# A change to a kernel

A Trainium2 kernel in Tile. Each change is traced through the code before it is run; then its result is given, and at the end why.

## The inputs

From the reference program:

~~~python
D_MODEL = 1024
BATCH = 1
SEQ = 256
DEPTH = 1
HEAD_DIM = 64
SB_HEADS = 8
DIL_GROUPS = ((128, 1), (512, 4), (2048, 16))
DIL_HEADS_PER_GROUP = 4
N_DIL_GROUPS = len(DIL_GROUPS)
DIL_HEADS = DIL_HEADS_PER_GROUP * N_DIL_GROUPS
SB_WIDTH = SB_HEADS * HEAD_DIM
DIL_WIDTH = DIL_HEADS * HEAD_DIM
DIL_OUT_WIDTH = DIL_HEADS_PER_GROUP * HEAD_DIM
IN_COLS = 3 * SB_WIDTH + 3 * DIL_WIDTH + 2 * D_MODEL
Q_BLOCK = 128
ROPE_THETA = 10000.0
PEER_HEADS = 8
PEER_NKEYS = 128
PEER_EXPERTS = PEER_NKEYS * PEER_NKEYS
PEER_QDIM = 256
PEER_HALF = PEER_QDIM // 2
PEER_TOPK = 16
PEER_TOKEN_CHUNK = 128
N_MOD = 6
EPS = 1e-6
PLE_DIM = 256
SGU_CHUNK = 128
SGU_GROUPS = 8
SGU_WIDTH = D_MODEL
SGU_GROUP_DIM = SGU_WIDTH // SGU_GROUPS
ATT_HEADS = 16
ATT_WIDTH = ATT_HEADS * HEAD_DIM
MOBA_BLOCK = 256
MOBA_TOPK = 3
Q_CHUNK = 64
REL_BUCKETS = 32
REL_MAX_DIST = 1024
D_FF = 4 * D_MODEL
SPLITS = (SGU_WIDTH, SGU_WIDTH, ATT_WIDTH, ATT_WIDTH, ATT_WIDTH, D_MODEL, D_MODEL)
def setup_inputs(seed=0):
    out = dict(first_inputs(seed))
    for name, value in second_inputs(seed + 1).items():
        if name != "x":
            out[name + "_2"] = value
    return out
def setup_inputs(seed=0):
    import zlib
    import numpy as np
    out = dict(_drawn_inputs(seed))
    spreads = {}
    factors = {'b_ada': 5.446,
     'g_mix': 8.0,
     'g_ffn': 6.124,
     'ln_v_g_2': 4.943,
     'ln_v_b_2': 8.0,
     'norm_ple_g_2': 26.278}
    for name, (base, spread) in spreads.items():
        noise = np.random.default_rng([zlib.crc32(name.encode()), seed]).standard_normal(out[name].shape)
        drawn = base * np.exp(spread * noise) if base else spread * noise
        out[name] = __import__('jax').numpy.asarray(drawn.astype(out[name].dtype))
    for name, factor in factors.items():
        out[name] = (out[name] * factor).astype(out[name].dtype)
    return out
~~~

## The kernel

This version passes the check below. Parts that the changes do not touch are left out, as marked.

~~~python
import math
from contextlib import ExitStack
import numpy as np
import concourse.bass as bass
import concourse.tile as tile
from concourse import mybir
from concourse._compat import with_exitstack
F32 = mybir.dt.float32
F32R = mybir.dt.float32r
F16 = mybir.dt.float16
U32 = mybir.dt.uint32
AF = mybir.ActivationFunctionType
OP = mybir.AluOpType
# ... lines 14 to 16 left out
P = 128
T = 256
D = 1024
KD = D // P
EPS = 1e-6
NEG = -1e30
SET_EXP, SET_LN, SET_GELU = 0, 6, 11
VEC = {n: i for i, n in enumerate(
# ... lines 25 to 34 left out
GROUP = 32
TB = 16
WSCALE = 2.0 ** 14
class Stream:
    def __init__(self, nc, raw, hl, items):
        self.nc, self.raw, self.hl, self.items = nc, raw, hl, items
        self.tiles = {}
# ... lines 42 to 44 left out
        self.lo_pool = 0.0
# ... lines 46 to 50 left out
            t = self.raw.tile([P, 2048], F32, name="wraw")
# ... lines 52 to 54 left out
    def process(self):
        nc = self.nc
        kind, _, fn = self.items[self.nproc]
        t = self.tiles.pop(self.nproc)
        if kind == "w":
# ... lines 60 to 62 left out
            self.lo_acc += self.lo_pool
# ... lines 64 to 73 left out
    def next(self, name):
# ... lines 75 to 77 left out
        assert got == name, (got, name)
        self.taken += 1
        return hi, lo
    def ahead(self, n):
        while len(self.ready) < self.taken + n and self.nproc < len(self.items):
            self.process()
    def until(self, pred):
        while not pred():
            self.process()
@with_exitstack
def block_kernel(ctx: ExitStack, tc: tile.TileContext, A, out, tap=lambda *a: None):
    nc = tc.nc
    ctx.enter_context(tc.manual_schedule())
    const = ctx.enter_context(tc.tile_pool(name="const", bufs=1))
    raw = ctx.enter_context(tc.tile_pool(name="raw", bufs=RAW_BUFS))
    hlp = ctx.enter_context(tc.tile_pool(name="hl", bufs=HL_BUFS))
    psA = ctx.enter_context(tc.tile_pool(name="psA", bufs=2, space=PSUM))
    dram = ctx.enter_context(tc.tile_pool(name="dram", bufs=1, space=DRAM))
    table = [None]
    def act_set(i):
        if table[0] != i:
            nc.scalar.add_instruction(mybir.InstLoadActFuncSet(
                name=nc.get_next_instruction_name(), ins=[], outs=[], act_func_set_id=i))
            table[0] = i
# ... lines 102 to 117 left out
    act_set(SET_EXP)
    nc.scalar.activation(scol, col("c", 0, KD), AF.Tanh, scale=0.5)
    nc.vector.scalar_tensor_tensor(scol, scol, 1.0, col("c", 0, KD), op0=OP.add, op1=OP.mult)
    nc.vector.tensor_scalar(scol, scol, 0.5, None, op0=OP.mult)
    SH1, SC1, GT1, SH2, SC2, GT2 = (i * KD for i in range(6))
    ada_done = [0] * 6
    hpool = ctx.enter_context(tc.tile_pool(name="hpool", bufs=1))
    adap = ExitStack()
    adps = adap.enter_context(tc.tile_pool(name="adps", bufs=1, space=PSUM))
    ap_pool = adap.enter_context(tc.tile_pool(name="adap", bufs=1))
    acc = ap_pool.tile([P, D], F32, name="adacc")
    acc0 = [acc, ap_pool.tile([P, D], F32, name="adacc2")]
    def ada_step(part, kk):
        def fn(t):
            acc = acc0[part % 2]
            for k in (2 * kk, 2 * kk + 1):
                w = t[:, (k % 2) * D:(k % 2 + 1) * D]
                if k == 0:
                    nc.vector.tensor_scalar(acc, w, scol[:, 0:1], None, op0=OP.mult)
                else:
                    nc.vector.scalar_tensor_tensor(acc, w, scol[:, k:k + 1], acc, op0=OP.mult, op1=OP.add)
# ... lines 139 to 144 left out
    def total(part, acc):
        ps = []
        def fn():
# ... lines 148 to 160 left out
            if part == 1:
                nc.vector.tensor_scalar(gsc[:, 0:KD], m, 1.0, None, op0=OP.add)
            if part == 2:
                nc.vector.tensor_scalar(m, m, 0.5, None, op0=OP.mult)
            if part == 4:
                nc.vector.scalar_tensor_tensor(gsc[:, KD:], m, 1.0, col("g_ffn", 0, KD), op0=OP.add, op1=OP.mult)
# ... lines 167 to 170 left out
    def add(name, n):
# ... lines 172 to 175 left out
    add("w_in", 19)
    add("sbo", 2)
    for i in range(19, 23):
        add_at("w_in", i)
    add("dilo", 1)
    add("w_out", 4)
    add("pq", 8)
# ... lines 183 to 189 left out
    add("w_in2", 28)
    add("w_out2", 4)
# ... lines 192 to 196 left out
    add("ple", 1)
    add("gate", 4)
    items = ada[:8]
    rest = ada[8:]
    for i, m in enumerate(mains):
        items.append(m)
        if rest and (i < 4 or i > 11):
            items.append(rest.pop(0))
    ws = Stream(nc, raw, hlp, items)
    spread = dram.tile([16, P, 384], F32, name="spread")
    def rel_table(rp):
        if True:
            rb = rp.tile([32, 16], F32, name="rb")
            nc.gpsimd.dma_start(rb, A["rel"])
            oh = rp.tile([32, 2, 384], F32, name="ohr")
            nc.gpsimd.dma_start(oh, A["ohrel"])
            ps = psA.tile([P, 2, T], F32, name="mm")
            pv = ps.rearrange("p a b -> p (a b)")
            nc.tensor.matmul(pv[:16, 0:384], rb, oh[:, 0, :], start=True, stop=True)
            v = rp.tile([16, 384], F32, name="relv")
            nc.vector.tensor_add(v, pv[:16, 0:384], oh[:16, 1, :])
            relrow = dram.tile([16, 384], F32, name="relrow")
            nc.gpsimd.dma_start(relrow, v)
            return [lambda i=i: nc.gpsimd.dma_start(
                spread[4 * i:4 * i + 4], bass.AP(tensor=relrow.tensor, offset=relrow.offset + 4 * i * 384,
                                                 ap=[[384, 4], [0, P], [1, 384]])) for i in range(4)]
    def mm3(ps, pairs):
        n = len(pairs)
        for i, (lh, ll, rh, rl) in enumerate(pairs):
            nc.tensor.matmul(ps, lh, rh, start=i == 0, stop=False)
            nc.tensor.matmul(ps, lh, rl, start=False, stop=False)
            nc.tensor.matmul(ps, ll, rh, start=False, stop=i == n - 1)
    def mm3k(ps, pairs_of):
        for k in range(KD):
            for j in range(2):
                (lh, ll, rh, rl) = pairs_of(j, k)
# ... lines 233 to 239 stand in the diff
        res = []
        for j in range(0, nt, 2):
            ps = psA.tile([P, 2, T], F32, name="mm")
            if by_k:
                mm3k(ps, lambda jj, k: (hv[:, k, jj * P:(jj + 1) * P], lv[:, k, jj * P:(jj + 1) * P],
# ... lines 245 to 256 stand in the diff
        ps = psA.tile([P, 2, T], F32, name="mm")
        if by_k:
            mm3k(ps, lambda tt, k: (h[0][:, k, tt * P:(tt + 1) * P], h[1][:, k, tt * P:(tt + 1) * P],
# ... lines 260 to 265 stand in the diff
    def accumulate(acc, hi, lo, ah, al, first, last):
        hv, lv = (x.rearrange("p (i d) -> p i d", i=2) for x in (hi, lo))
        for d, i in ([(d, i) for d in range(8) for i in range(2)] if last else
                     [(d, i) for i in range(2) for d in range(8)]):
            ps = acc[d // 2][:, d % 2, :]
            c = slice(d * P, (d + 1) * P)
            nc.tensor.matmul(ps, hv[:, i, c], ah[:, i, :], start=first and i == 0 and d % 2 == 0, stop=False,
                             skip_group_check=True)
            nc.tensor.matmul(ps, hv[:, i, c], al[:, i, :], start=False, stop=False, skip_group_check=True)
            nc.tensor.matmul(ps, lv[:, i, c], ah[:, i, :], start=False, stop=last and i == 1, skip_group_check=True)
    def split(pool, src, shape, tag, bufs=None):
        kw = {} if bufs is None else {"bufs": bufs}
        hi = pool.tile(shape, F32R, name=tag + "h", **kw)
        lo = pool.tile(shape, F32R, name=tag + "l", **kw)
        nc.scalar.copy(hi, src)
        nc.vector.tensor_sub(lo, src, hi)
        return hi, lo
    def open_pool(name, bufs, **kw):
        return tc.tile_pool(name=name, bufs=bufs, reuse_waits="tile", **kw)
    def squares(pool, src, scale=None):
        sq = pool.tile([P, 2, T], F32, name="sq")
        if scale is None:
            nc.scalar.activation(sq, src, AF.Square)
        else:
            for j in range(2):
                nc.scalar.activation(sq[:, j, :], src[:, j, :], AF.Square, scale=scale[:, j:j + 1])
        return sq
    def ssum2(ps, a, b, first, last):
        for j in range(2):
            nc.tensor.matmul(ps[:, 0, :], ones, a[:, j, :], start=first and j == 0, stop=last and j == 1,
                             skip_group_check=True)
            nc.tensor.matmul(ps[:, 1, :], ones, b[:, j, :], start=False, stop=last and j == 1, skip_group_check=True)
    def ssum(ps, sq, first, last):
        for j in range(2):
            nc.tensor.matmul(ps, ones, sq[:, j, :], start=first and j == 0, stop=last and j == 1)
    rv = const.tile([P, 2, T], F32, name="rv")
    rA, rB = rv[:, 0, :], rv[:, 1, :]
    def rsqrt(pool, v, r):
        act_set(SET_LN)
        y = pool.tile([P, T], F32, name="ny")
        nc.scalar.activation(y, v, AF.Ln)
        nc.scalar.activation(y, y, AF.Exp, scale=-0.5)
        t = pool.tile([P, T], F32, name="nt")
        nc.vector.tensor_mul(t, y, y)
        nc.vector.tensor_mul(t, t, v)
        nc.vector.tensor_scalar(t, t, -0.5, 1.5, op0=OP.mult, op1=OP.add)
        nc.vector.tensor_mul(r, y, t)
    def rstd(pool, ps, r):
        v = pool.tile([P, T], F32, name="nv")
        nc.vector.tensor_scalar(v, ps, 1.0 / D, EPS, op0=OP.mult, op1=OP.add)
        rsqrt(pool, v, r)
    def new_h():
        return hpool.tile([P, KD, T], F32R, name="hh"), hpool.tile([P, KD, T], F32R, name="hlo")
    def scaled(h, k, src, g):
        nc.scalar.activation(h[0][:, k, :], src[:, k, :], AF.Identity, scale=g[:, k:k + 1])
        nc.vector.scalar_tensor_tensor(h[1][:, k, :], src[:, k, :], g[:, k:k + 1], h[0][:, k, :],
                                       op0=OP.mult, op1=OP.subtract)
    def block1():
        es = ExitStack()
        with open_pool("np", 1) as np_, open_pool("psN", 1, space=PSUM) as psN, \
                open_pool("npq", 2) as nq:
            ps = psN.tile([P, T], F32, name="ssq")
            for j in range(0, KD, 2):
                ssum(ps, squares(nq, xT[:, j:j + 2, :]), j == 0, j == KD - 2)
            rstd(np_, ps, rA)
            xn = np_.tile([P, KD, T], F32, name="xn")
            for k in range(KD):
                nc.vector.scalar_tensor_tensor(xn[:, k, :], xT[:, k, :], col("g_mix", k), rA, op0=OP.mult, op1=OP.mult)
            while ws.nproc < 8:
                ws.process()
            while later:
                for f in list(later):
                    f()
            ws.lo_pool = 1.0
            ws.ahead(1)
            ws.lo_pool = 0.0
            h = new_h()
            for k in range(KD + 1):
                if k < KD:
                    nc.vector.tensor_scalar(xn[:, k, :], xn[:, k, :], gsc[:, k:k + 1], modc[:, SH1 + k:SH1 + k + 1],
                                            op0=OP.mult, op1=OP.add)
# ... lines 347 to 349 left out
        b1 = es.enter_context(open_pool("b1", 1))
        ac = es.enter_context(open_pool("b1c", 2))
# ... lines 352 to 366 left out
        def rope(dst, ps):
            t = ac.tile([P, 2, 2, T], F32, name="dsT")
# ... lines 369 to 374 left out
        pz = pes.enter_context(tc.tile_pool(name="pz", bufs=2, space=PSUM))
        pf = pes.enter_context(tc.tile_pool(name="pf", bufs=1, space=PSUM))
# ... lines 377 to 381 left out
        def sb_z(i):
# ... lines 383 to 386 left out
            lL = ac.tile([P, 2, 384], F32, name="ds")
# ... lines 388 to 391 left out
            nc.vector.scalar_tensor_tensor(L, z, 0.0, l, op0=OP.max, op1=OP.add)
# ... lines 393 to 405 left out
        def sb_o(i):
            _, l = st.pop(i)
# ... lines 408 to 425 left out
        def dl_z(i, pd):
# ... lines 427 to 434 left out
            s = ac.tile([P, 3, T], F32, name="ds")
            sv = s[:, :, 0:n]
            nc.vector.scalar_tensor_tensor(sv, z[:, 0:3, 0:n], 0.125, dmask[:, t, :, 0:n], op0=OP.mult, op1=OP.add)
            m = ac.tile([P, 4], F32, name="dm")
            nc.vector.tensor_reduce(m[:, 0:1], sv, axis=AX.XY, op=OP.max)
            nc.vector.tensor_scalar(m[:, 1:2], m[:, 0:1], -1.0, None, op0=OP.mult)
            nc.scalar.activation(sv, sv, AF.Exp, bias=m[:, 1:2], accum_out=m[:, 2:3])
            nc.vector.reciprocal(m[:, 3:4], m[:, 2:3])
            nc.vector.tensor_scalar(sv, sv, m[:, 3:4], None, op0=OP.mult)
            dst[i] = s
        def dl_t(i, pd):
# ... lines 446 to 449 left out
            for g in range(3):
                for kt in range(t + 1):
                    nc.tensor.transpose(pt[:, j, :], s[:, g, kt * P:(kt + 1) * P], ident)
                    j += 1
            sT = ac.tile([P, 6, P], F32, name="dsT")
            nc.scalar.copy(sT[:, 0:j, :], pt[:, 0:j, :])
            dst[i] = sT
        def dl_o(i, pd):
            hh, t = divmod(i, 2)
            sT = dst.pop(i)
# ... lines 460 to 464 left out
            for g in range(3):
                for kt in range(t + 1):
                    c = (4 * g + hh) * 64
                    nc.tensor.matmul(o[r, t * P:(t + 1) * P], vd[:, kt, c:c + 64], sT[:, j, :],
# ... lines 469 to 480 left out
        for u in range(2):
            ps = unit_T("w_in", h, by_k=u == 0)
            nc.scalar.activation(qs[:, 2 * u:2 * u + 2, :], ps, AF.Copy, scale=0.125)
        for u in range(2):
            ps = unit_T("w_in", h)
            nc.scalar.copy(ks[:, 2 * u:2 * u + 2, :], ps)
        s = 0
        for u in range(2):
            ps = unit_tok("w_in", h)
# ... lines 490 to 492 left out
        for dst_t in (qd, kd):
            for g in range(3):
                ps = unit_T("w_in", h)
# ... lines 496 to 498 left out
        for u in range(3):
            ps = unit_tok("w_in", h)
# ... lines 501 to 504 left out
        act_set(SET_EXP)
        with tc.tile_pool(name="pd", bufs=1, space=PSUM) as pd:
            s = 0
            def gates(dst_t, also=()):
                nonlocal s
                for u in range(4):
                    ps = unit_T("w_in", h)
# ... lines 512 to 515 left out
                        also[u]()
            def gated(ps, j, gt, dst_t):
                nc.vector.scalar_tensor_tensor(dst_t[:, j:j + 2, :], gt[:, j:j + 2, :], 1.0, ps, op0=OP.add, op1=OP.mult)
            gates(sgs)
            for u in range(2):
                for x, ps in enumerate(unit_T("sbo", osb, kt=4, nt=4)):
                    gated(ps, 4 * u + 2 * x, sgs, sgs)
                dl_step(s, pd)
                s += 1
            spreads = rel_table(b1)
            gates(sgd, spreads)
            while s < 10:
                dl_step(s, pd)
                s += 1
        mg = [hpool.tile([P, KD, T], F32R, name=n) for n in ("hh", "hlo")]
        hi, lo = ws.next("dilo")
        hv, lv = (x.rearrange("p (k n) -> p k n", k=2) for x in (hi, lo))
        for j in range(0, KD, 2):
            ps = psA.tile([P, 2, T], F32, name="mm")
            for jj in range(2):
                c = slice((j + jj) * P, (j + jj + 1) * P)
                mm3(ps[:, jj, :], [(hv[:, k, c], lv[:, k, c], odl[0][:, k, :], odl[1][:, k, :]) for k in range(2)])
            gated(ps, j, sgd, sgd)
            nc.vector.tensor_add(sgs[:, j:j + 2, :], sgs[:, j:j + 2, :], sgd[:, j:j + 2, :])
            nc.scalar.copy(mg[0][:, j:j + 2, :], sgs[:, j:j + 2, :])
            nc.vector.tensor_sub(mg[1][:, j:j + 2, :], sgs[:, j:j + 2, :], mg[0][:, j:j + 2, :])
        tap("merged", sgs)
        while later:
            for f in list(later):
                f()
        assert all(n == 4 for n in ada_done)
        es.close()
        es = ExitStack()
        ac = es.enter_context(open_pool("np", 2))
        psN = es.enter_context(open_pool("psN", 1, space=PSUM))
# ... lines 551 to 557 stand in the diff
                nc.vector.scalar_tensor_tensor(xT[:, j, :], ps[:, jj, :], modc[:, GT1 + j:GT1 + j + 1], xT[:, j, :],
                                               op0=OP.mult, op1=OP.add)
            sqs.append(squares(ac, xT[:, v, :]))
            if u:
                ssum(pn, sqs.pop(0), u == 1, False)
        ssum(pn, sqs.pop(0), False, True)
        rstd(ac, pn, rA)
        tap("x1", xT)
        es.close()
    def peer():
        es = ExitStack()
        pp = es.enter_context(open_pool("pp", 1))
        p2 = es.enter_context(open_pool("p2", 2))
        rts = ExitStack()
        rt = rts.enter_context(open_pool("rt", 1, side="right"))
        sub = [rt.tile([P, 16, P], F32, name=f"sub{tt}") for tt in range(2)]
        with open_pool("s1", 1) as s1:
            keys = s1.tile([P, 16, P], F32, name="keys")
            nc.gpsimd.dma_start(keys.rearrange("p a b -> p (a b)"), A["keys"])
            qT = s1.tile([P, 16, T], F32, name="qT")
            h = new_h()
            ys = []
            for k in range(KD + 1):
                if k < KD:
                    y = s1.tile([P, T], F32, name="nyk", bufs=3)
                    nc.vector.scalar_tensor_tensor(y, xT[:, k, :], gsc[:, KD + k:KD + k + 1], rA, op0=OP.mult,
                                                   op1=OP.mult)
                    nc.scalar.activation(h[0][:, k, :], y, AF.Identity, bias=modc[:, SH2 + k:SH2 + k + 1])
                    ys.append(y)
                if k:
                    nc.vector.scalar_tensor_tensor(h[1][:, k - 1, :], ys[k - 1], modc[:, SH2 + k - 1:SH2 + k],
                                                   h[0][:, k - 1, :], op0=OP.add, op1=OP.subtract)
            for u in range(8):
                ps = unit_T("pq", h, by_k=u == 0)
                nc.scalar.copy(qT[:, 2 * u:2 * u + 2, :], ps)
            for tt in range(2):
                for b in range(4):
                    ps = psA.tile([P, 2, T], F32, name="mm")
                    pv = ps.rearrange("p a b -> p (a b)")
                    for j in range(4):
                        i = 4 * b + j
                        nc.tensor.matmul(pv[:, j * P:(j + 1) * P], qT[:, i, tt * P:(tt + 1) * P], keys[:, i, :],
                                         start=True, stop=True)
                    nc.scalar.copy(sub[tt][:, 4 * b:4 * b + 4, :], pv.rearrange("p (a b) -> p a b", b=P))
# ... lines 602 to 617 left out
        def topk(tt, hd):
            for p in range(2):
                tmp = rt.tile([P, T], F32, name="tmp", bufs=2)
                top16(s16[:, hd, p, :], i16[:, hd, p, :], sub[tt][:, 2 * hd + p, :], tmp[:, 0:P])
# ... lines 622 to 628 left out
        def decode(tt):
# ... lines 630 to 637 left out
            ij = ijs[tt] = rt.tile([P, 3, 128], F32, name="ij")
            for x in range(2):
# ... lines 640 to 643 left out
                nc.vector.tensor_reduce(ij[:, x, :].rearrange("p (a b) -> p a b", b=16), eq, axis=AX.X, op=OP.add)
            e = ij[:, 2, :].rearrange("p (a b) -> p a b", b=16)
            nc.vector.tensor_sub(e, best, best[:, :, 0:1].to_broadcast([P, 8, 16]))
        def weigh(tt):
            e = ijs[tt][:, 2, :].rearrange("p (a b) -> p a b", b=16)
            act_set(SET_EXP)
            nc.scalar.activation(e, e, AF.Exp)
            sm = rt.tile([P, 2, 8], F32, name="sm")
            nc.vector.tensor_reduce(sm[:, 0, :], e, axis=AX.X, op=OP.add)
            nc.vector.reciprocal(sm[:, 1, :], sm[:, 0, :])
            nc.vector.tensor_scalar(sm[:, 1, :], sm[:, 1, :], WSCALE, None, op0=OP.mult)
            nc.vector.tensor_mul(e, e, sm[:, 1, :, None].to_broadcast([P, 8, 16]))
        def turn(tt):
            ij = ijs.pop(tt)
# ... lines 658 to 660 left out
            c = slice(tt * P, (tt + 1) * P)
# ... lines 662 to 665 left out
        pv_ = es.enter_context(open_pool("pv", 1, space=PSUM))
        pgs = ExitStack()
        pg = pgs.enter_context(open_pool("pg", 2, space=PSUM))
        ras = ExitStack()
        ra = ras.enter_context(open_pool("ra", 1))
        rings = [ra.tile([P, RING_A, T], F32, name="ringA")]
        def ring(i, n):
            got, o = [], 0
            while o < n:
# ... lines 675 to 681 left out
        def do_u(n):
            ps = unit_T("u", h)
            (dst, _, _), = ring(2 * n, 2)
            act_set(SET_GELU)
# ... lines 686 to 695 left out
            nc.vector.tensor_mul(o1, oi, w1[:, None, c].to_broadcast(gs))
            nc.vector.tensor_mul(oi, oi, w2[:, None, c].to_broadcast(gs))
            return oj, o1, oi
        gates = [(g, b) for g in range(4) for b in range(T // TB)]
        hot, gps = {}, []
        def gate_apply():
            if gps:
                g, b, gp = gps.pop(0)
                gi = gp.rearrange("p (t i) -> p i t", t=TB)
                for a, o, m in ring(g * GROUP, GROUP):
                    a = a[:, :, b * TB:(b + 1) * TB]
                    nc.vector.scalar_tensor_tensor(a, gi[:, o:o + m, :], 1.0 / WSCALE, a, op0=OP.mult, op1=OP.mult)
        def gate_step():
            gate_apply()
            g, b = gates.pop(0)
            if gates:
                hot[gates[0]] = hots(*gates[0])
            oj, o1, oi = hot.pop((g, b))
            gp = pg.tile([P, 512], F32, name="g")
            for t in range(TB):
                gv = gp[:, t * GROUP:(t + 1) * GROUP]
                nc.tensor.matmul(gv, oj[:, :, t], o1[:, :, t], start=True, stop=False)
                nc.tensor.matmul(gv, oj[:, :, t], oi[:, :, t], start=False, stop=True)
            gps.append((g, b, gp))
        acc2 = [pv_.tile([P, 2, T], F32, name=f"va{j}") for j in range(4)]
        av = {}
        def v_ahead(n):
            (src, _, _), = ring(2 * n, 2)
            av[n] = split(p2, src, [P, 2, T], "av")
        def do_v(n):
            hi, lo = ws.next("v")
            ah, al = av.pop(n)
            accumulate(acc2, hi, lo, ah, al, n == 0, n == nu - 1)
        nb = T // TB
        gu = GROUP // 2
# ... lines 731 to 741 stand in the diff
                    decode(n // 8)
            if n in (9, 17):
                weigh(n // 16)
            if n in (10, 18):
                turn(n // 16)
            if n == 18:
                rts.close()
                rb = ras.enter_context(open_pool("rb", 1, side="right"))
# ... lines 750 to 756 stand in the diff
            g, i = divmod(n, gu)
            if i == gu - 1:
                gate_apply()
# ... lines 760 to 773 stand in the diff
        nq = end.enter_context(open_pool("npq", 4, side="right"))
        pn = psN.tile([P, 2, T], F32, name="ssq")
        sqs = []
        for j in range(KD):
            nc.vector.scalar_tensor_tensor(xT[:, j, :], acc2[j // 2][:, j % 2, :], modc[:, GT2 + j:GT2 + j + 1],
                                           xT[:, j, :], op0=OP.mult, op1=OP.add)
            scaled(h, j, xT, gfm)
# ... lines 781 to 802 stand in the diff
        es = ExitStack()
        bm = es.enter_context(open_pool("bm", 1))
        vv = bm.tile([P, 2, D], F32, name="vv")
        ps0 = unit_tok("w_in2", h, by_k=True)
        ws.ahead(HL_BUFS)
        factors()
        ps1 = unit_tok("w_in2", h)
        e2 = ExitStack()
        b2 = e2.enter_context(open_pool("b2", 1))
        ac = e2.enter_context(open_pool("b2c", 2))
        rows = bm.tile([P, 2 * D], F32, name="rows")
        nc.gpsimd.dma_start(rows, bass.AP(tensor=A["rows"].tensor, offset=A["rows"].offset, ap=[[0, P], [1, 2 * D]]))
        bsp = b2.tile([P, 8, P], F32, name="bsp")
        nc.gpsimd.dma_start(bsp.rearrange("p a b -> p (a b)"),
                            bass.AP(tensor=A["bsp"].tensor, offset=A["bsp"].offset, ap=[[0, P], [1, D]]))
        wsp = b2.tile([P, 8, P], F32, name="wsp")
        nc.gpsimd.dma_start(wsp, A["wsp"])
        bias = b2.tile([P, 16, T], F32, name="bias")
        nc.gpsimd.dma_start(bias, bass.AP(tensor=spread.tensor, offset=spread.offset + 127,
                                          ap=[[383, P], [P * 384, 16], [1, T]]))
        nc.gpsimd.tensor_mul(wsp, wsp, cst[:, None, C_TRIL:C_TRIL + P].to_broadcast([P, 8, P]))
        ya = b2.tile([P, KD, T], F32, name="ya")
        qT = b2.tile([P, KD, T], F32, name="qT")
        kT = b2.tile([P, KD, T], F32, name="kT")
        va = b2.tile([P, 2, D], F32, name="va")
        yb = b2.tile([P, KD, T], F32, name="yb")
        scl = b2.tile([P, 2], F32, name="scl")
        rB2 = rB[:, None, :].to_broadcast([P, 2, T])
        for u in range(4):
            ps = (ps0, ps1)[u] if u < 2 else unit_tok("w_in2", h)
            if u == 0:
                act_set(SET_GELU)
                for tt in range(2):
                    dg = ac.tile([P, P], F32, name="dg")
                    nc.vector.scalar_tensor_tensor(dg, rB[:, tt * P:(tt + 1) * P], 1.0, ident, op0=OP.mult,
                                                   op1=OP.mult, accum_out=scl[:, tt:tt + 1])
            for tt in range(2):
                nc.scalar.activation(vv[:, tt, u * T:(u + 1) * T], ps[:, tt, :], AF.Gelu_apprx_tanh,
                                     scale=scl[:, tt:tt + 1])
        for u in range(4):
            ps = unit_T("w_in2", h)
# ... lines 844 to 846 left out
            for k in (2 * u, 2 * u + 1):
                nc.vector.scalar_tensor_tensor(xT[:, k, :], xT[:, k, :], col("g_final", k), rA, op0=OP.mult, op1=OP.mult)
        tap("xb", xT)
        def layer_norm(tt):
            x = vv[:, tt, :]
            stt = ac.tile([P, 2, 6], F32, name="bst")
            for i in range(2):
                nc.vector.bn_stats(stt[:, i, :], x[:, i * 512:(i + 1) * 512])
            mv = ac.tile([P, 8], F32, name="bmv")
            nc.vector.bn_aggr(mv[:, 0:2], stt)
            nc.vector.tensor_scalar(mv[:, 2:3], mv[:, 1:2], EPS, None, op0=OP.add)
# ... lines 858 to 861 left out
            nc.vector.tensor_scalar(mv[:, 4:5], mv[:, 4:5], -0.5, 1.5, op0=OP.mult, op1=OP.add)
            nc.vector.tensor_mul(mv[:, 3:4], mv[:, 3:4], mv[:, 4:5])
            nc.vector.tensor_scalar(x, x, mv[:, 0:1], mv[:, 3:4], op0=OP.subtract, op1=OP.mult)
            nc.vector.tensor_mul(x, x, rows[:, 0:D])
            nc.vector.tensor_add(x, x, rows[:, D:2 * D])
        pes = ExitStack()
        pz = pes.enter_context(tc.tile_pool(name="pz2", bufs=2, space=PSUM))
        pf = pes.enter_context(tc.tile_pool(name="pf2", bufs=1, space=PSUM))
        def mix(g):
# ... lines 871 to 873 left out
            t = ac.tile([P, 2, P], F32, name="mxs")
# ... lines 875 to 878 left out
        def at_z(i):
            r = slice(64 * (i % 2), 64 * (i % 2) + 64)
            z = pz.tile([P, 384], F32, name="z2")
            nc.tensor.matmul(z[:, 0:P], qT[r, i // 2, 0:P], kT[r, i // 2, 0:P], start=True, stop=True)
            nc.tensor.matmul(z[:, P:384], qT[r, i // 2, P:T], kT[r, i // 2, :], start=True, stop=True)
            s = ac.tile([P, 384], F32, name="as")
            nc.vector.tensor_add(s[:, 0:P], z[:, 0:P], bias[:, i, P:T])
            nc.vector.tensor_add(s[:, P:384], z[:, P:384], bias[:, i, :])
            m = ac.tile([P, 8], F32, name="am")
            nc.vector.tensor_reduce(m[:, 0:1], s[:, 0:P], axis=AX.X, op=OP.max)
            nc.vector.tensor_reduce(m[:, 1:2], s[:, P:384], axis=AX.X, op=OP.max)
            nc.vector.tensor_scalar(m[:, 2:4], m[:, 0:2], -1.0, None, op0=OP.mult)
            nc.scalar.activation(s[:, 0:P], s[:, 0:P], AF.Exp, bias=m[:, 2:3], accum_out=m[:, 4:5])
            nc.scalar.activation(s[:, P:384], s[:, P:384], AF.Exp, bias=m[:, 3:4], accum_out=m[:, 5:6])
            nc.vector.reciprocal(m[:, 6:8], m[:, 4:6])
            nc.scalar.activation(s[:, 0:P], s[:, 0:P], AF.Identity, scale=m[:, 6:7])
            nc.scalar.activation(s[:, P:384], s[:, P:384], AF.Identity, scale=m[:, 7:8])
            st[i] = s
        def at_t(i):
            s = st[i]
            pt = pf.tile([P, 384], F32, name="apt")
            for j in range(3):
                nc.tensor.transpose(pt[:, j * P:(j + 1) * P], s[:, j * P:(j + 1) * P], ident)
            sT = ac.tile([P, 384], F32, name="asT")
            nc.scalar.copy(sT, pt)
            st[i] = sT
        def at_o(i):
            sT = st.pop(i)
            r = slice(64 * (i % 2), 64 * (i % 2) + 64)
            if i % 2 == 0:
                st["o"] = pf.tile([P, T], F32, name="ao")
            o = st["o"]
            c = slice(64 * i, 64 * i + 64)
            nc.tensor.matmul(o[r, 0:P], va[:, 0, c], sT[:, 0:P], start=True, stop=True)
            nc.tensor.matmul(o[r, P:T], va[:, 0, c], sT[:, P:2 * P], start=True, stop=False)
# ... lines 914 to 932 stand in the diff
                act_set(SET_LN)
                layer_norm(0)
# ... lines 935 to 952 stand in the diff
            if 0 < b < 3:
                mix(3 * b - 1)
        def gate(ps, name):
            t = ac.tile([P, 2, T], F32, name=name)
            nc.vector.tensor_mul(t, ps, rB2)
# ... lines 958 to 971 stand in the diff
            nc.vector.tensor_add(t, t, ya[:, v, :])
            nc.scalar.copy(mg[0][:, v, :], t)
            nc.vector.tensor_sub(mg[1][:, v, :], t, mg[0][:, v, :])
        assert step[0] == 18
        tap("yb", yb)
        e2.close()
        pes.close()
        tail(mg)
        es.close()
# ... lines 981 to 987 stand in the diff
        ph = split(b3, pf_in, [P, 2, T], "ph")
        pn = psN.tile([P, T], F32, name="ssq")
# ... lines 990 to 996 stand in the diff
                scaled(h, k, xT, col("norm_ffn", 0, KD))
            sqs.append(squares(ac, xT[:, v, :]))
            if u:
                ssum(pn, sqs.pop(0), u == 1, False)
        tap("x3", xT)
        with tc.tile_pool(name="pff", bufs=1, space=PSUM) as pff:
            acc2 = [pff.tile([P, 2, T], F32, name=f"fa{j}") for j in range(4)]
            hid = {}
            def ff1(n):
                ps = unit_T("ff1", h, by_k=n == 0)
                r = ac.tile([P, 2, T], F32, name="fr")
                nc.scalar.activation(r, ps, AF.Relu)
                fh = ac.tile([P, 2, T], F32R, name="fh")
                fl = ac.tile([P, 2, T], F32R, name="fl")
                nc.vector.tensor_mul(r, r, r)
                nc.scalar.copy(fh, r)
                nc.vector.tensor_sub(fl, r, fh)
                hid[n] = (fh, fl)
            def ff2(n):
                fh, fl = hid.pop(n)
                hi, lo = ws.next("ff2")
                accumulate(acc2, hi, lo, fh, fl, n == 0, n == 15)
            ff1(0)
            ssum(pn, sqs.pop(0), False, True)
            rstd(ac, pn, rA)
            nc.vector.tensor_mul(rA, rA, rA)
            for n in range(16):
                if n + 1 < 16:
                    ff1(n + 1)
                ff2(n)
            h = new_h()
            rA2 = rA[:, None, :].to_broadcast([P, 2, T])
            pn = psN.tile([P, T], F32, name="ssq")
            for j in range(0, KD, 2):
                v = slice(j, j + 2)
                t = ac.tile([P, 2, T], F32, name="fr")
                nc.vector.tensor_mul(t, acc2[j // 2], rA2)
                nc.vector.tensor_add(xT[:, v, :], xT[:, v, :], t)
# ... lines 1035 to 1042 stand in the diff
        hv, lv = (x.rearrange("p (k n) -> p k n", k=2) for x in (hi, lo))
        for j in range(0, KD, 2):
            ps = psA.tile([P, 2, T], F32, name="mm")
            for jj in range(2):
# ... lines 1047 to 1065 stand in the diff
            if u:
                ssum(pn2, sqs.pop(0), u == 1, False)
        ssum(pn2, sqs.pop(0), False, True)
        rstd(ac, pn2, rA)
        g = col("norm_final", 0, KD)
        ov = out
        o = b3.tile([P, KD, T], F32, name="o")
        for k in range(KD):
            nc.vector.scalar_tensor_tensor(o[:, k, :], xT[:, k, :], g[:, k:k + 1], rA, op0=OP.mult, op1=OP.mult)
            if k % 2:
                nc.sync.dma_start(ov[:, k - 1:k + 1, :], o[:, k - 1:k + 1, :])
        es.close()
    block1()
    adap.close()
    block2(*peer())
def _cols(w):
    k, n = w.shape
    return np.ascontiguousarray(w.reshape(k // P, P, n // 256, 256).transpose(2, 1, 0, 3)).reshape(n // 256, P, -1)
def _wide(w, kt, n):
    r, c = w.shape
    a = w.reshape(r // (kt * P), kt, P, c // n, n).transpose(0, 3, 2, 1, 4)
    return np.ascontiguousarray(a).reshape(-1, P, kt * n)
def _vec8(v):
    return np.ascontiguousarray(np.asarray(v).reshape(-1, P).T)
def _consts():
    i = np.arange(P)
    c = np.zeros((P, NCONST), np.float32)
    c[:, C_ID:C_ID + P] = np.eye(P)
    c[:, C_NTRI:C_NTRI + P] = np.where(i[:, None] > i[None, :], -1.0, 0.0)
    c[:, C_NONE:C_NONE + P] = -1.0
    c[:, C_SB:C_SB + P] = i[:, None] < i[None, :]
    c[:, C_TRIL:C_TRIL + P] = i[:, None] <= i[None, :]
    c[:, C_IOTA:C_IOTA + P] = i[None, :]
    c1 = np.zeros((P, NCONST1), np.float32)
    half = 32
# ... lines 1101 to 1106 left out
    for tt in range(2):
        t = tt * P + i
        for g, (w, r) in enumerate(((128, 1), (512, 4), (2048, 16))):
            d = t[:, None] - s[None, :]
            m[:, tt, g][(d >= 0) & (d <= w) & (d % r == 0)] = 0.0
# ... lines 1112 to 1122 left out
def _pack(i):
# ... lines 1124 to 1130 left out
    w = f["w_ada"][0].reshape(4, 2, P, 6, D).transpose(3, 0, 2, 1, 4)
    a["w_ada"] = np.ascontiguousarray(w).reshape(24, P, 2 * D)
    w = f["w_in"][0]
    def halves(c0):
        x = w[:, c0:c0 + 768].reshape(D, 3, 4, 2, 32)
        return x.transpose(0, 1, 3, 2, 4).reshape(D, 768)
# ... lines 1137 to 1139 left out
    a["w_out"] = _cols(f["w_out"][0])
# ... lines 1141 to 1150 left out
    a["w_in2"] = _cols(np.concatenate(parts, axis=1))
    a["w_out2"] = _cols(f["w_out_2"][0])
    a["ff1"] = _cols(f["w_ff1_2"][0])
    a["ff2"] = _wide(f["w_ff2_2"][0], 2, 1024)
    a["gate"] = _cols(f["w_ple_gate_2"][0])
# ... lines 1156 to 1162 left out
def kernel(**inputs):
# ... lines 1164 to 1174 left out
    return np.ascontiguousarray(y.transpose(1, 0, 2).reshape(D, T).T).reshape(1, T, D)
~~~

## The check

Each version is built for the chip and then run in the instruction-level simulator with its race detector on. The run must end, and the outputs must be finite and agree with the reference within bounds. A version can fail by a data race, a semaphore race, a deadlock, NaN or inf, wrong values, a read of memory that it has not written, or a refusal by the build. The simulator fills memory that was never written with NaN and refuses most reads of bytes that still belong to an earlier tile. Tile gives a tile its slot at its first write; tiles of one tag take their slots in the order in which the code first writes them, while other ready work may be reordered; a deadlock over slots is found when the kernel is built. The race detector takes semaphore waits and drains, with what follows from them, as order. Queue order serves between TensorE's matmuls and transposes, except in the row-tile case below; on another engine it does not order a compute instruction's write after an earlier compute instruction's read, whatever the distance. It also counts as data races, when nothing orders them, two engines on one PSUM bank and 32-partition quadrant, reads included; two matmuls from different row tiles of one tiling mode into one bank and quadrant; and two Pool instructions in which different Q7 cores both read or both write the same 16 partitions, the cores being counted from each operand's start partition. A wait on an engine's compute instruction covers its earlier compute instructions. Most reads of SBUF or PSUM bytes last written under another tensor's name are refused, padding included.

## Change 1, to the kernel above

~~~diff
--- before.py
+++ after.py
@@ -233,7 +233,7 @@
                 nc.tensor.matmul(ps[:, j, :], lh, rh, start=k == 0 and j == 0, stop=False, skip_group_check=True)
                 nc.tensor.matmul(ps[:, j, :], lh, rl, start=False, stop=False, skip_group_check=True)
                 nc.tensor.matmul(ps[:, j, :], ll, rh, start=False, stop=k == KD - 1, skip_group_check=True)
-    def unit_T(name, h, kt=KD, nt=2, by_k=False):
+    def unit_T(name, h, kt=KD, nt=2, by_k=False, mid=None):
         hi, lo = ws.next(name)
         hv = hi.rearrange("p (k n) -> p k n", k=kt)
         lv = lo.rearrange("p (k n) -> p k n", k=kt)
@@ -245,12 +245,14 @@
                                         h[0][:, k, :], h[1][:, k, :]))
                 return ps
             for jj in range(2):
+                if jj and mid:
+                    mid()
                 c = (j + jj) * P
                 mm3(ps[:, jj, :], [(hv[:, k, c:c + P], lv[:, k, c:c + P], h[0][:, k, :], h[1][:, k, :])
                                    for k in range(kt)])
             res.append(ps)
         return res if len(res) > 1 else res[0]
-    def unit_tok(name, h, by_k=False):
+    def unit_tok(name, h, by_k=False, mid=None):
         hi, lo = ws.next(name)
         hv = hi.rearrange("p (k n) -> p k n", k=KD)
         lv = lo.rearrange("p (k n) -> p k n", k=KD)
@@ -260,6 +262,8 @@
                                     hv[:, k, :], lv[:, k, :]))
             return ps
         for tt in range(2):
+            if tt and mid:
+                mid()
             s = slice(tt * P, (tt + 1) * P)
             mm3(ps[:, tt, :], [(h[0][:, k, s], h[1][:, k, s], hv[:, k, :], lv[:, k, :]) for k in range(KD)])
         return ps
@@ -551,7 +555,7 @@
         pn = psN.tile([P, T], F32, name="ssq")
         sqs = []
         for u in range(4):
-            ps = unit_T("w_out", mg)
+            ps = unit_T("w_out", mg, by_k=u == 0)
             v = slice(2 * u, 2 * u + 2)
             for jj in range(2):
                 j = 2 * u + jj
@@ -731,11 +735,9 @@
         ws.lo_pool = 1.0
         for n in range(2 * gu):
             do_u(n)
-            due = 4 * nb - min(nb, -(-(n - 18) * nb // (2 * gu - 20))) if n >= 19 else 4 * nb
+            due = 4 * nb - min(nb + 1, -(-(n - 18) * (nb + 1) // (2 * gu - 19))) if n >= 19 else 4 * nb
             while len(gates) > due:
                 gate_step()
-            if n == 2 * gu - 1:
-                gate_apply()
             if n < 16:
                 topk(n // 8, n % 8)
                 if n % 8 == 7:
@@ -750,7 +752,7 @@
                 rings.append(rb.tile([P, RING_B, T], F32, name="ringB"))
                 ws.lo_pool = 0.5
                 hot[gates[0]] = hots(*gates[0])
-        assert len(gates) == 3 * nb
+        assert len(gates) == 3 * nb - 1
         v_ahead(0)
         ws.lo_pool = 0.0
         for n in range(nu):
@@ -760,14 +762,18 @@
             if n + 1 < nu:
                 v_ahead(n + 1)
             do_v(n)
-            due = max(0, (3 - g) * nb - min(nb, i + 1 + (i >= 4) + (i >= 9)))
-            while len(gates) > due:
+            if gates:
                 gate_step()
             if n + 2 * gu < nu:
                 do_u(n + 2 * gu)
+            elif n == 2 * gu:
+                ws.lo_pool = 0.3
+            elif n == 3 * gu:
+                ws.lo_pool = 0.0
         pgs.close()
         ras.close()
         h = new_h()
+        act_set(SET_LN)
         end = ExitStack()
         psN = end.enter_context(open_pool("psN", 1, space=PSUM, side="right"))
         np_ = end.enter_context(open_pool("npe", 1, side="right"))
@@ -781,22 +787,17 @@
             if j % 2:
                 v = slice(j - 1, j + 1)
                 sqs.append((squares(nq, xT[:, v, :]), squares(nq, xT[:, v, :], col("g_final", j - 1, 2))))
-            if j in (3, 5):
-                a, b = sqs.pop(0)
-                ssum2(pn, a, b, j == 3, False)
         tap("x2", xT)
         es.close()
         def factors():
-            while sqs:
-                a, b = sqs.pop(0)
-                ssum2(pn, a, b, False, not sqs)
-            rstd(np_, pn[:, 0, :], rA)
-            v = np_.tile([P, T], F32, name="nv")
-            nc.vector.tensor_mul(v, rA, rA)
-            nc.vector.tensor_mul(v, v, pn[:, 1, :])
-            nc.vector.tensor_scalar(v, v, 1.0 / D, EPS, op0=OP.mult, op1=OP.add)
-            rsqrt(np_, v, rB)
-            nc.vector.tensor_mul(rB, rB, rA)
+            for i, (a, b) in enumerate(sqs):
+                ssum2(pn, a, b, i == 0, i == len(sqs) - 1)
+            v = np_.tile([P, 2, T], F32, name="nv2")
+            nc.vector.tensor_scalar(v[:, 0, :], pn[:, 0, :], 1.0 / D, EPS, op0=OP.mult, op1=OP.add)
+            nc.vector.tensor_scalar(v[:, 1, :], v[:, 0, :], EPS, None, op0=OP.mult)
+            nc.vector.scalar_tensor_tensor(v[:, 1, :], pn[:, 1, :], 1.0 / D, v[:, 1, :], op0=OP.mult, op1=OP.add)
+            rsqrt(np_, v[:, 1, :], rB)
+            rsqrt(np_, v[:, 0, :], rA)
             end.close()
         return h, factors
     def block2(h, factors):
@@ -914,19 +915,20 @@
             nc.tensor.matmul(o[r, P:T], va[:, 1, c], sT[:, 2 * P:384], start=False, stop=True)
             if i % 2:
                 nc.scalar.copy(yb[:, i // 2, :], o)
-        def at_step(s):
-            if s < 16:
-                at_z(s)
+        step = [0]
+        def first():
+            if step[0] < 16:
+                at_z(step[0])
+        def fill():
+            s = step[0]
+            step[0] += 1
             if 0 <= s - 1 < 16:
                 at_t(s - 1)
             if 0 <= s - 2 < 16:
                 at_o(s - 2)
-        step = [0]
-        def fill():
-            at_step(step[0])
-            step[0] += 1
         for b in range(4):
-            ps = unit_T("w_in2", h)
+            m = first if b else None
+            ps = unit_T("w_in2", h, mid=m)
             nc.vector.scalar_tensor_tensor(qT[:, 2 * b:2 * b + 2, :], ps, 0.125, rB2, op0=OP.mult, op1=OP.mult)
             if b == 0:
                 ws.lo_pool = 1.0
@@ -935,18 +937,16 @@
             else:
                 ws.lo_pool = 0.0
                 fill()
-            if b:
                 mix(3 * b - 3)
-            ps = unit_T("w_in2", h)
+            ps = unit_T("w_in2", h, mid=m)
             nc.vector.tensor_mul(kT[:, 2 * b:2 * b + 2, :], ps, rB2)
             if b == 0:
                 layer_norm(1)
                 act_set(SET_EXP)
             else:
                 fill()
-            if b:
                 mix(3 * b - 2)
-            ps = unit_tok("w_in2", h)
+            ps = unit_tok("w_in2", h, mid=first)
             for tt in range(2):
                 nc.scalar.activation(va[:, tt, b * T:(b + 1) * T], ps[:, tt, :], AF.Identity, scale=scl[:, tt:tt + 1])
             fill()
@@ -958,14 +958,14 @@
             nc.scalar.activation(t, t, AF.Tanh, scale=0.5)
             return t
         for u in range(4):
-            t = gate(unit_T("w_in2", h), "gt")
+            t = gate(unit_T("w_in2", h, mid=first), "gt")
             yv = ya[:, 2 * u:2 * u + 2, :]
             nc.vector.scalar_tensor_tensor(yv, t, 1.0, yv, op0=OP.add, op1=OP.mult)
             fill()
         tap("ya", ya)
         mg = [bm.tile([P, KD, T], F32R, name=n) for n in ("vv", "rows")]
         for u in range(4):
-            t = gate(unit_T("w_in2", h), "gt")
+            t = gate(unit_T("w_in2", h, mid=first), "gt")
             fill()
             v = slice(2 * u, 2 * u + 2)
             nc.vector.scalar_tensor_tensor(t, t, 1.0, yb[:, v, :], op0=OP.add, op1=OP.mult)
@@ -981,7 +981,7 @@
     def tail(mg):
         es = ExitStack()
         b3 = es.enter_context(open_pool("b3", 1))
-        ac = es.enter_context(open_pool("b3c", 3))
+        ac = es.enter_context(open_pool("b3c", 4))
         psN = es.enter_context(open_pool("psN", 1, space=PSUM))
         pf_in = b3.tile([P, 2, T], F32, name="pin")
         nc.gpsimd.dma_start(pf_in, A["p"])
@@ -990,7 +990,7 @@
         h = new_h()
         sqs = []
         for u in range(4):
-            ps = unit_T("w_out2", mg)
+            ps = unit_T("w_out2", mg, by_k=u == 0)
             v = slice(2 * u, 2 * u + 2)
             nc.vector.scalar_tensor_tensor(xT[:, v, :], ps, 0.5, xT[:, v, :], op0=OP.mult, op1=OP.add)
             for k in (2 * u, 2 * u + 1):
@@ -1035,8 +1035,6 @@
                 for k in (j, j + 1):
                     scaled(h, k, xT, col("norm_ple", 0, KD))
                 sqs.append(squares(ac, xT[:, v, :]))
-                if len(sqs) > 2:
-                    ssum(pn, sqs.pop(0), j == 4, False)
         tap("x4", xT)
         pj = b3.tile([P, KD, T], F32, name="pj")
         hi, lo = ws.next("ple")
@@ -1047,19 +1045,21 @@
                 c = slice((j + jj) * P, (j + jj + 1) * P)
                 mm3(ps[:, jj, :], [(hv[:, k, c], lv[:, k, c], ph[0][:, k, :], ph[1][:, k, :]) for k in range(2)])
             nc.scalar.activation(pj[:, j:j + 2, :], ps, AF.Copy, scale=0.5)
-        while sqs:
-            ssum(pn, sqs[0], False, len(sqs) == 1)
-            sqs.pop(0)
+        for i, sq in enumerate(sqs):
+            ssum(pn, sq, i == 0, i == 3)
+        sqs = []
         rstd(ac, pn, rB)
         rB2 = rB[:, None, :].to_broadcast([P, 2, T])
         act_set(SET_EXP)
         pn2 = psN.tile([P, T], F32, name="ssq2")
         for u in range(4):
-            ps = unit_T("gate", h)
+            ps = unit_T("gate", h, by_k=u == 0)
             v = slice(2 * u, 2 * u + 2)
             t = ac.tile([P, 2, T], F32, name="gt3")
             nc.vector.tensor_mul(t, ps, rB2)
             nc.scalar.activation(t, t, AF.Tanh, scale=0.5)
+            if u == 3:
+                act_set(SET_LN)
             nc.vector.scalar_tensor_tensor(t, t, 1.0, pj[:, v, :], op0=OP.add, op1=OP.mult)
             nc.vector.tensor_add(xT[:, v, :], xT[:, v, :], t)
             sqs.append(squares(ac, xT[:, v, :]))
~~~

### Trace

1. Hunks in order.
- `unit_T`, `unit_tok`: new argument `mid`, called between the two halves of a `psA` tile "mm".
- `w_out`: first unit goes `by_k`.
- First peer loop: `due` now spends nb+1 gates; the `gate_apply()` at n == 31 is removed; the assert becomes 3*nb-1.
- Second peer loop: one `gate_step` per trip while gates remain; `lo_pool` set to 0.3 at n == 32 and 0.0 at n == 48; `act_set(SET_LN)` after the loop.
- End of peer: the `ssum2` calls at j == 3 and j == 5 are removed. `factors()` now does all of them, with new tile "nv2" and two `rsqrt` calls.
- Attention: `at_step` is split into `first` (`at_z`) and `fill` (`at_t`, `at_o`).
- Tail: pool "b3c" goes from 3 to 4 buffers; `by_k` for the first `w_out2` and `gate` units; `ssum` calls gathered after the "ple" loop; `SET_LN` moves before the last squares.

2. `by_k` on "w_out" and the others. `mm3k` starts only at `k == 0 and j == 0`. The [P,2,T] fp32 tile is 2 KiB, one bank. By the Trainium skill's PSUM page, one `first_mm` clears the bank's bits and the later group overwrites where bits are clear, so j=1 at k=0 overwrites and then adds. The values are sound.

3. Gate counts, first loop: nb=16, gu=16, 64 gates. n=19: ceil(17/13)=2, due 62. n=25: ceil(119/13)=10, due 54. n=31: 17, due 47. The assert wants 47. The first step at n=19 finds its `hot` entry, because n=18 sets it.

4. Does `v_ahead(0)` read ungated data now that the n=31 `gate_apply` is gone? Seventeen steps compute (0,0) to (0,15) and (1,0). Each step opens with `gate_apply()` for the previous one, so the 17th applies (0,15). Group 0 is complete and only (1,0) is pending. It is applied at n=0, over chunks 32..63, which `do_u(16..31)` already wrote.

5. Second loop. n=0: apply (1,0), compute (1,1). n=14: compute (1,15). n=15: `if i == gu - 1` applies (1,15), then `v_ahead(16)` reads chunks 32,33, fully gated. The step at n=15 then computes (2,0); its apply comes at n=16, after `do_u(47)` wrote chunks 94,95. n=31: (2,15) applied before `v_ahead(32)`; then (3,0) computed. n=46: (3,15) is the last gate, remaining 0. n=47 applies it. Pending `gp` tiles never exceed the two of `pg`. The `elif` arms are reached at n=32 and n=48, since n+32 is not below 64 there.

6. Squares at the end of peer. The printed line is `nq = end.enter_context(open_pool("npq", 4, side="right"))` and no hunk touches it. `squares(nq, ...)` makes one tile "sq" per call, and each odd j makes two. So j=1,3,5,7 make eight tiles of one tag with four slots.

7. Was four enough before? j=1: tiles 1,2. j=3: tiles 3,4, then `ssum2` at j == 3 reads 1,2. j=5: tiles 5,6 take those slots, then `ssum2` reads 3,4. j=7: tiles 7,8. At most four are live at any trace point, so yes.

8. Now: j=1 fills two slots, j=3 the other two. At j=5 the first write of tile 5 is `nc.scalar.activation(sq, src, AF.Square)`. Its slot comes free only when tile 1's reader is done. That reader is now `ssum2(pn, a, b, i == 0, ...)` in `factors()`, which `block2` calls after `ps0 = unit_tok("w_in2", h, by_k=True)` and `ws.ahead(HL_BUFS)`.

9. Can that `ssum2` get through first? The kernel enters `tc.manual_schedule()`, so the traced order per engine is what is being relied on. On TensorE the matmuls of `ps0` stand before the `ssum2` matmuls. Those of k=6 and k=7 read `h[0][:, 6, :]` and `h[0][:, 7, :]`, written by `scaled(h, j, xT, gfm)` on ScalarE at j=6 and j=7. On ScalarE these stand after the j=5 squares. The cycle is: j=5 square waits for the slot of tile 1; tile 1 waits for `ssum2`; `ssum2` stands behind `ps0`; `ps0` waits for `scaled` at k=6; that stands behind the j=5 square.

10. Does a freer order break the cycle? There is no data edge from `ps0` to `ssum2`, so a scheduler that hoisted `ssum2` of pair 0 above `ps0` could escape. Nothing printed hoists it. The same diff raises "b3c" from 3 to 4 where the tail now holds four squares, so live tiles are being counted against slots in traced order. "npq" has no such growth.

11. `factors` arithmetic: v0 = pn0/D+EPS; v1 = pn1/D + EPS*v0. The old result was rA/sqrt(rA²·pn1/D+EPS), and with rA² = 1/v0 that equals 1/sqrt(v1). `ssum2` starts only on i=0, j=0, and half 1 overwrites on clear bits. "ny" and "nt" in the one-slot pool are reused after their last DVE read. The values agree. The VectorE instructions each take at most one PSUM tensor.

12. Attention steps. b=0 gives one `first`/`fill` pair: `at_z(0)` after `qT`, `kT` chunks 0,1 are written. b=1: `at_z(1,2,3)` read chunks 0,1,1. b=2: 4,5,6 read chunks 2,2,3, written at b=1. b=3: 7,8,9 read chunks 3,4,4. The eight gate units run steps 10..17, so `assert step[0] == 18` holds. `at_o(15)` comes in step 17, before the u=3 read of `yb`. The order `at_z(s)`, `at_t(s-1)`, `at_o(s-2)` is kept.

13. Tail: the "ple" region holds four squares in four slots; `ssum(pn, sq, i == 0, i == 3)` starts once and stops on the fourth. The gate squares follow in trace order. `act_set(SET_LN)` at u == 3 stands after the last Tanh. "b3c" growth is one slot per tag; the space total cannot be formed from the printed lines.

14. Weighing. Gate accounting, attention steps, accumulation and arithmetic all close. One fault stands: eight live "sq" tiles in four slots of "npq", with the releasing reader placed behind work that depends on later ScalarE instructions. The forecast is a slot deadlock found when the kernel is built, first met at the j=5 square. The remaining doubt is whether the builder would move the `ssum2` matmuls ahead.

Verdict before the run: it deadlocks (chance of passing: 6 in 100).

### Result

The version deadlocked.

~~~text
DeadlockException: Deadlock detected!
Tile wraw_13553 (needed by I-13554, InstDMACopy from kernel.py::52) is waiting for a slot of tag 'wraw' (without tag= or offset=, a tile's tag is its name) of pool 'raw' (bufs=4); all of that tag's slots are held by wraw_13262, wraw_13320, wraw_13378, wraw_13432.
Tile sq_13526 (needed by I-13527, InstActivation from kernel.py::292) is waiting for a slot of tag 'sq' (without tag= or offset=, a tile's tag is its name) of pool 'npq' (bufs=4); all of that tag's slots are held by sq_13504, sq_13506, sq_13515, sq_13517.
If the tiles on a line above must be live at the same time, raise bufs= for their tag or give some of them another tag.
  line 1171, in kernel: with tile.TileContext(nc) as tc:
~~~

## Trying a fix

Steps 6 to 10 found it. The second message line is the activation of tile 5, `sq_13526`, with `sq_13504`, `sq_13506`, `sq_13515` and `sq_13517` holding the four slots of `npq`. The `wraw` line likely only follows. Eight slots keep the late `ssum2` calls.

~~~diff
--- before.py
+++ after.py
@@ -778,5 +778,5 @@
         psN = end.enter_context(open_pool("psN", 1, space=PSUM, side="right"))
         np_ = end.enter_context(open_pool("npe", 1, side="right"))
-        nq = end.enter_context(open_pool("npq", 4, side="right"))
+        nq = end.enter_context(open_pool("npq", 8, side="right"))
         pn = psN.tile([P, 2, T], F32, name="ssq")
         sqs = []
~~~

Four odd trips make two squares each, so eight slots let all of ScalarE's squares and `scaled` calls run before `ps0`. The four added slots cost 8 KiB per partition. `ras.close()` has released the rings by then, and `factors()` closes `end` before `b2` opens, so space is likely enough. The remaining risk is a second fault hidden behind the deadlock, such as the space of `b3c` with four buffers in the tail. Chance of passing: 85 in 100.

The patched version passed the check.

The run confirms that eight slots remove the deadlock, that the larger pool fits and that no second fault stood behind it; the patched version was not run on a chip. The patch cures the fault and adds no order. It gives up 8 KiB per partition until `end.close()`, and no part of the change. The forecast's "likely enough" on space, and its doubt over `b3c`, rested on left-out sizes. No hunk was tested alone.

## Why change 1 failed

By the message, tiles of one tag that must be live at the same time need as many slots, or some of them another tag. Where there are fewer slots than tiles, the last reader of an earlier tile must be able to run before the first write of the tile that takes its slot. Before the change, `if j in (3, 5):` with its `ssum2` supplied such a reader inside the loop, so four slots were enough. The change took the reader away and left the count.

On a chip. The build stops while the instructions are being ordered, so no program exists and nothing reaches a chip.

The trace in hindsight. The verdict was right, and by the right cause. Steps 6 to 9 decided it, and they hold.

Step 10's "Nothing printed hoists it" rested on ordering by the builder; the result settles that doubt. The patched version passed with the lines of steps 3 to 5 and 11 to 13 unchanged, which supports those steps without testing any of them alone. The `wraw` wait was not foreseen.

To carry over. When a change moves the reads of a rotating tag out of the loop that writes it, count the tiles now live together against `bufs`. Then check whether the first release stands behind work that needs instructions after the blocked write.
